# Remapping the projection PSUM banks, retiming the last softmax tasks and the gate step, and splitting the final gate sum over two banks

A Trainium2 kernel in raw Bass, reviewed for correctness before it was run.

## The reference

~~~python
import math
import jax, jax.numpy as jnp
from jax import lax
import numpy as np
D_MODEL = 1024
BATCH = 1
SEQ = 256
DEPTH = 2
CHUNK = 64
Q_BLOCK = 128
SPARSE_Q_BLOCK = 64
D_MIX = D_MODEL
D_A = D_MIX // 2
D_B = D_MIX - D_A
HEAD_DIM = 64
A_HEADS = D_A // HEAD_DIM
B_HEADS = D_B // (2 * HEAD_DIM)
B_VDIM = 2 * HEAD_DIM
IDX_HEADS = 4
IDX_DIM = 64
TOPK_MAX = 256
ROPE_THETA = 500000.0
ROT_DIM = HEAD_DIM // 4
EPS = 1e-6
D_PLE = 256
NEG_INF = -1e30
D_IN = 3 * D_A + IDX_HEADS * IDX_DIM + IDX_DIM + IDX_HEADS + D_A + 4 * D_B
kernel_name = "hybrid_dsa_diffattn_sandwich_ple"
def _rmsnorm(x, g):
    x32 = x.astype(jnp.float32)
    y = x32 * lax.rsqrt(jnp.mean(x32 * x32, axis=-1, keepdims=True) + EPS)
    return (y * g.astype(jnp.float32)).astype(x.dtype)
def _rope_tables(seq, dtype):
    pos = jnp.arange(seq, dtype=jnp.float32)
    inv = ROPE_THETA ** (-jnp.arange(0, ROT_DIM, 2, dtype=jnp.float32) / ROT_DIM)
    ang = pos[:, None] * inv[None, :]
    return jnp.cos(ang).astype(dtype), jnp.sin(ang).astype(dtype)
def _partial_rope(x, cos, sin):
    half = ROT_DIM // 2
    x1 = x[..., :half]
    x2 = x[..., half:ROT_DIM]
    c = cos[None, :, None, :]
    s = sin[None, :, None, :]
    return jnp.concatenate([x1 * c - x2 * s, x2 * c + x1 * s, x[..., ROT_DIM:]], axis=-1)
def _to_blocks(a, blk):
    b, s = a.shape[:2]
    return a.reshape((b, s // blk, blk) + a.shape[2:]).swapaxes(0, 1)
def _from_blocks(a):
    nb, b, blk = a.shape[:3]
    return a.swapaxes(0, 1).reshape((b, nb * blk) + a.shape[3:])
def _split_in(z):
    sizes = (D_A, D_A, D_A, IDX_HEADS * IDX_DIM, IDX_DIM, IDX_HEADS, D_A,
             B_HEADS * 2 * HEAD_DIM, B_HEADS * 2 * HEAD_DIM, B_HEADS * B_VDIM, D_B)
    offs = [int(o) for o in np.cumsum(sizes)[:-1]]
    return jnp.split(z, offs, axis=-1)
def _dsa_attention(q, k, v, qi, ki, wi, top_k):
    seq = q.shape[1]
    spos = jnp.arange(seq, dtype=jnp.int32)
    ki32 = ki.astype(jnp.float32)
    def block(args):
        qb, qib, wib, tpos = args
        limit = (tpos // CHUNK + 1) * CHUNK
        dots = jnp.einsum('bqhd,bsd->bqhs', qib.astype(jnp.float32), ki32) * (IDX_DIM ** -0.5)
        iscore = jnp.einsum('bqhs,bqh->bqs', jax.nn.relu(dots), wib.astype(jnp.float32))
        adm = spos[None, :] < limit[:, None]
        iscore = jnp.where(adm[None], iscore, -jnp.inf)
        _, idx = lax.top_k(iscore, top_k)
        valid = idx < limit[None, :, None]
        kg = jax.vmap(lambda kk, ii: kk[ii])(k, idx)
        vg = jax.vmap(lambda vv, ii: vv[ii])(v, idx)
        logits = jnp.einsum('bqhd,bqkhd->bhqk', qb, kg).astype(jnp.float32) * (HEAD_DIM ** -0.5)
        logits = jnp.where(valid[:, None], logits, NEG_INF)
        probs = jax.nn.softmax(logits, axis=-1).astype(v.dtype)
        return jnp.einsum('bhqk,bqkhd->bqhd', probs, vg)
    out = lax.map(block, (_to_blocks(q, SPARSE_Q_BLOCK), _to_blocks(qi, SPARSE_Q_BLOCK),
                          _to_blocks(wi, SPARSE_Q_BLOCK), spos.reshape(-1, SPARSE_Q_BLOCK)))
    out = _from_blocks(out)
    return out.reshape(out.shape[0], seq, -1)
def _diff_attention(q, k, v, lam, lam_init, sub_g):
    seq = q.shape[1]
    spos = jnp.arange(seq, dtype=jnp.int32)
    schunk = spos // CHUNK
    def block(args):
        qb, tpos = args
        allowed = schunk[None, :] <= (tpos // CHUNK)[:, None]
        logits = jnp.einsum('bqhcd,bshcd->bchqs', qb, k).astype(jnp.float32) * (HEAD_DIM ** -0.5)
        logits = jnp.where(allowed, logits, NEG_INF)
        probs = jax.nn.softmax(logits, axis=-1)
        attn = (probs[:, 0] - lam * probs[:, 1]).astype(v.dtype)
        return jnp.einsum('bhqs,bshe->bqhe', attn, v)
    out = _from_blocks(lax.map(block, (_to_blocks(q, Q_BLOCK), spos.reshape(-1, Q_BLOCK))))
    out = _rmsnorm(out, sub_g) * (1.0 - lam_init)
    return out.reshape(out.shape[0], seq, -1)
def setup_inputs(seed: int = 0) -> dict:
    key = jax.random.key(seed)
    ks = jax.random.split(key, 14)
    f32 = jnp.float32
    def nrm(k, shape, scale):
        return jax.random.normal(k, shape, f32) * scale
    return {
        "x": nrm(ks[0], (BATCH, SEQ, D_MODEL), 1.0),
        "p": nrm(ks[1], (DEPTH, BATCH, SEQ, D_PLE), 1.0),
        "pre_norm_g": 1.0 + nrm(ks[2], (DEPTH, D_MODEL), 0.02),
        "w_in": nrm(ks[3], (DEPTH, D_MODEL, D_IN), D_MODEL ** -0.5),
        "w_out": nrm(ks[4], (DEPTH, D_MIX, D_MODEL), D_MIX ** -0.5),
        "post_norm_g": 1.0 + nrm(ks[5], (DEPTH, D_MODEL), 0.02),
        "lambda_q1": nrm(ks[6], (DEPTH, HEAD_DIM), 0.1),
        "lambda_k1": nrm(ks[7], (DEPTH, HEAD_DIM), 0.1),
        "lambda_q2": nrm(ks[8], (DEPTH, HEAD_DIM), 0.1),
        "lambda_k2": nrm(ks[9], (DEPTH, HEAD_DIM), 0.1),
        "subln_g": 1.0 + nrm(ks[10], (DEPTH, B_VDIM), 0.02),
        "w_ple_gate": nrm(ks[11], (DEPTH, D_MODEL, D_MODEL), D_MODEL ** -0.5),
        "w_ple_proj": nrm(ks[12], (DEPTH, D_PLE, D_MODEL), D_PLE ** -0.5),
        "ple_norm_g": 1.0 + nrm(ks[13], (DEPTH, D_MODEL), 0.02),
    }
def reference(x, p, pre_norm_g, w_in, w_out, post_norm_g, lambda_q1, lambda_k1, lambda_q2,
              lambda_k2, subln_g, w_ple_gate, w_ple_proj, ple_norm_g):
    bsz, seq, _ = x.shape
    top_k = min(TOPK_MAX, seq // 4)
    cos, sin = _rope_tables(seq, x.dtype)
    for i in range(DEPTH):
        h = _rmsnorm(x, pre_norm_g[i])
        z = h @ w_in[i]
        qa, ka, va, qi, ki, wi, ga, qb, kb, vb, gb = _split_in(z)
        qa = _partial_rope(qa.reshape(bsz, seq, A_HEADS, HEAD_DIM), cos, sin)
        ka = _partial_rope(ka.reshape(bsz, seq, A_HEADS, HEAD_DIM), cos, sin)
        va = va.reshape(bsz, seq, A_HEADS, HEAD_DIM)
        qi = _partial_rope(qi.reshape(bsz, seq, IDX_HEADS, IDX_DIM), cos, sin)
        ki = _partial_rope(ki[:, :, None, :], cos, sin)[:, :, 0, :]
        wi = wi * (IDX_HEADS ** -0.5)
        oa = _dsa_attention(qa, ka, va, qi, ki, wi, top_k)
        qb = _partial_rope(qb.reshape(bsz, seq, B_HEADS * 2, HEAD_DIM), cos, sin).reshape(bsz, seq, B_HEADS, 2, HEAD_DIM)
        kb = _partial_rope(kb.reshape(bsz, seq, B_HEADS * 2, HEAD_DIM), cos, sin).reshape(bsz, seq, B_HEADS, 2, HEAD_DIM)
        vb = vb.reshape(bsz, seq, B_HEADS, B_VDIM)
        lam_init = 0.8 - 0.6 * math.exp(-0.3 * i)
        lam = (jnp.exp(jnp.sum(lambda_q1[i].astype(jnp.float32) * lambda_k1[i].astype(jnp.float32)))
               - jnp.exp(jnp.sum(lambda_q2[i].astype(jnp.float32) * lambda_k2[i].astype(jnp.float32)))
               + lam_init)
        ob = _diff_attention(qb, kb, vb, lam, lam_init, subln_g[i])
        y = jnp.concatenate([oa * jax.nn.silu(ga), ob * jax.nn.silu(gb)], axis=-1) @ w_out[i]
        x = x + _rmsnorm(y, post_norm_g[i])
        gate = jax.nn.sigmoid(x @ w_ple_gate[i])
        e = (p[i] @ w_ple_proj[i]) * gate
        x = x + _rmsnorm(e, ple_norm_g[i])
    return x
_drawn_inputs = setup_inputs
def setup_inputs(seed=0):
    import zlib
    import numpy as np
    out = dict(_drawn_inputs(seed))
    spreads = {}
    factors = {}
    for name, (base, spread) in spreads.items():
        noise = np.random.default_rng([zlib.crc32(name.encode()), seed]).standard_normal(out[name].shape)
        drawn = base * np.exp(spread * noise) if base else spread * noise
        out[name] = __import__('jax').numpy.asarray(drawn.astype(out[name].dtype))
    for name, factor in factors.items():
        out[name] = (out[name] * factor).astype(out[name].dtype)
    return out
~~~

## The kernel before

This version passed the check below.

Parts that the change does not touch are left out, as marked.

~~~python
import math
from contextlib import ExitStack
import concourse.bass as bass
from concourse import mybir
DEPTH, SEQ, D_MODEL, D_PLE = 2, 256, 1024, 256
P = 128
NB = SEQ // P
KT = D_MODEL // P
HEAD = 64
CHUNK = 64
TOPK = min(256, SEQ // 4)
D_HALF = D_MODEL // 2
A_HEADS, B_HEADS, IDX_HEADS = 8, 4, 4
ROT = HEAD // 4
EPS = 1e-6
NEG = -1e30
INADMISSIBLE = -1e38
TAKEN = -3e38
IDX_W = IDX_HEADS * HEAD + HEAD + IDX_HEADS
N = 512
_sizes = [D_HALF, D_HALF, D_HALF, IDX_HEADS * HEAD, HEAD, IDX_HEADS, D_HALF, D_HALF, D_HALF, D_HALF, D_HALF]
_off = [sum(_sizes[:i]) for i in range(len(_sizes))]
COL = dict(QA=_off[0], KA=_off[1], VA=_off[2], IDX=_off[3], GA=_off[6], QB=_off[7], KB=_off[8], VB=_off[9],
           GB=_off[10])
KU = 2
IN_CHUNKS = ["IDX", "QB", "KB", "VB", "QA", "KA", "VA", "GB", "GA"]
UNITS = [("PLE", n, 0, KU, N) for n in range(2)]
for _c in IN_CHUNKS:
    UNITS += [(_c, 0, k, KU, IDX_W if _c == "IDX" else N) for k in range(0, KT, KU)]
WO_K = [4, 6, 0, 2]
for _c in ("WO", "WG"):
    UNITS += [(_c, n, k, KU, N) for n in range(2) for k in (WO_K if _c == "WO" else range(0, KT, KU))]
U = len(UNITS)
FIRST = {}
for _i, _u in enumerate(UNITS):
    FIRST.setdefault(_u[0], _i)
FIRST_OF = {}
for _i, _u in enumerate(UNITS):
    FIRST_OF.setdefault((_u[0], _u[1]), _i)
LAST_OF = {(_u[0], _u[1]): _i for _i, _u in enumerate(UNITS)}
UQ = KT // KU
B0_ORDER = [("PLE", 0), ("PLE", 1)] + [(c, 0) for c in IN_CHUNKS] + [("WO", 0), ("WO", 1), ("WG", 0), ("WG", 1)]
RAW_SLOTS, SLOTS = 5, 10
LENT = range(RAW_SLOTS, RAW_SLOTS + 6)
START = 10
HOLD = 2
LEAD, PACE = 8, 1.75
WARM = 4
UE = KU * N
PLACE = dict(
    lam=15,
    QB=[5, 3],
    KB=[9, 12],
    QA=[25, 29],
    KA=[32, 37],
    S=[12, 15, 18, 34, 42, 44],
    E=[13, 16, 24, 36, 43, 44],
    R=[16, 16, 19, 19, 24, 24, 40, 43, 44, 44, 44, 45],
    PT=[19, 23, 26, 40, 41, 45, 46, 50, 51],
    PV=[20, 25, 28, 42, 52, 52],
    glu=46,
    hv=[21, 27],
    hn=[23, 29],
    topk=[[0, 0, 2, 6, 6, 7, 10, 11], [12, 24, 24, 25, 26, 26, 27, 31]],
    y=[51, 52, 53])
S_WITH = {1: 2, 4: 5}
def layer_steps(L):
    out = []
    def mms(chunk, order, side):
        for i, (u, b) in enumerate(order):
            out.append(("mm", FIRST[chunk] + u, b))
            out.extend(side.get(i, ()))
    both = [(u, b) for u in range(UQ) for b in range(NB)]
    one = lambda b, n=UQ: [(u, b) for u in range(n)]
    ple = [(n, b) for n in range(2) for b in range(NB)]
    t8 = lambda src, b: [("t8", src, b, 0), ("t8", src, b, 1)]
    y8 = lambda b, half: [("t8", "y", b, half)]
    if L == 0:
        i0 = FIRST["IDX"]
        out += [("g8",), ("pT", 0), ("gb", 0), ("wh", 0), ("plo",), ("h0",), ("wl", 0), ("wh", 1), ("mm", 0, 0),
                ("mm", 0, 1), ("gb", 1), ("wl", 1), ("sq", 0), ("hh", 1, 0), ("var", 0), ("sq", 1), ("pow", 0),
                ("hh", 1, 1), ("nrm", 0, 0), ("wh", i0), ("var", 1), ("pow", 1), ("tp", 0, 0), ("nrm", 0, 1),
                ("emb", 0, 0), ("mm", 1, 0), ("wl", i0), ("ta", 0, 0), ("mm", 1, 1)]
        out += [("wh", i0 + 1), ("tp", 0, 1), ("tl", 0, 0), ("hi", i0, 0), ("ta", 0, 1), ("nrm", 1, 0),
                ("hi", i0 + 1, 0), ("lo", i0, 0), ("wh", i0 + 2), ("mm", i0, 0), ("nrm", 1, 1), ("tp", 1, 0),
                ("wh", i0 + 3), ("lo", i0 + 1, 0), ("tl", 0, 1), ("hi", i0 + 2, 0), ("emb", 0, 1), ("hi", i0 + 3, 0),
                ("wl", i0 + 1), ("tp", 1, 1), ("ta", 1, 0), ("lo", i0 + 2, 0), ("wl", i0 + 2), ("ta", 1, 1),
                ("lo", i0 + 3, 0), ("hi", i0, 1), ("wh", i0 + 4), ("mm", i0 + 1, 0), ("tl", 1, 0), ("hi", i0 + 1, 1),
                ("hi", i0 + 2, 1), ("tl", 1, 1), ("hi", i0 + 3, 1), ("emb", 1, 0), ("lo", i0, 1), ("wl", i0 + 3),
                ("emb", 1, 1), ("mm", i0, 1), ("mm", i0 + 2, 0), ("wh", i0 + 5), ("lo", i0 + 1, 1), ("wl", i0 + 4),
                ("lo", i0 + 2, 1), ("mm", i0 + 1, 1), ("mm", i0 + 3, 0), ("lo", i0 + 3, 1), ("wl", i0 + 5),
                ("mm", i0 + 2, 1), ("wh", i0 + 6), ("mm", i0 + 3, 1), ("wl", i0 + 6)]
        mms("QB", both, {0: [("wh", i0 + 7)], 1: [("wl", i0 + 7)], 3: [("TI", 0)], 5: [("TI", 1)], 7: [("D",)]})
    else:
        out += [("ple0", 1, 1, L - 1)]
        mms("PLE", ple, {0: t8("h", 0) + [("psq", 1, 1, L - 1), ("ple1", 1, L - 1)], 2: [("pre", 1, L)]})
        mms("IDX", one(0), {})
        mms("QB", one(0), {1: t8("h", 1), 3: [("TI", 0)]})
        mms("IDX", one(1), {})
        mms("QB", one(1), {2: [("TI", 1)], 3: [("D",)]})
    mid = [[] for _ in range(7 * len(both))]
    placed = [(PLACE["lam"], ("lam",)), (PLACE["glu"], ("glu", 0))]
    for kind in ("S", "E", "R", "PT", "PV"):
        placed += [(i, (kind, n)) for n, i in enumerate(PLACE[kind])]
    for kind in ("hv", "hn"):
        placed += [(i, (kind, b)) for b, i in enumerate(PLACE[kind])]
    for chunk in ("QB", "KB", "QA", "KA"):
        placed += [(i, ("T", chunk, b)) for b, i in enumerate(PLACE[chunk])]
    for b in range(NB):
        placed += [(i, ("topk", b, r)) for r, i in enumerate(PLACE["topk"][b])]
    placed += [(PLACE["y"][0], ("t8", "y", 0, 1)), (PLACE["y"][1], ("t8", "y", 0, 0)), (PLACE["y"][2], ("ylo", 0))]
    rank = {"glu": 0, "PV": 1, "PT": 2, "T": 3, "S": 4, "E": 5, "hv": 6, "hn": 7, "R": 8, "topk": 9,
            "lam": 10, "t8": 11, "ylo": 12}
    for i, step in sorted(placed, key=lambda q: (q[0], 4.5 if q[1] == ("PV", 3) else rank[q[1][0]], q[1][1:])):
        mid[i].append(step)
    for c, chunk in enumerate(["KB", "VB", "QA", "KA", "VA", "GB"]):
        mms(chunk, one(0) + one(1), dict(enumerate(mid[c * len(both):(c + 1) * len(both)])))
    mms("GA", one(0) + one(1), dict(enumerate(mid[6 * len(both):])))
    mixed = [(u, 0) for u in (0, 1, 2, 3, 4)] + [(u, 1) for u in (0, 1)] + [(u, 0) for u in (5, 6, 7)] \
        + [(u, 1) for u in (2, 3, 4, 5, 6, 7)]
    mms("WO", mixed, {0: y8(1, 1), 3: y8(1, 0), 4: [("ylo", 1), ("post0", 0, 0)], 10: [("post0", 0, 1)], 11: [("post1", 0), ("post0", 1, 0)],
                      14: t8("x", 0) + ([("pT", L + 1)] if L + 1 < DEPTH else [])})
    mms("WG", mixed, {0: [("post0", 1, 1)], 1: [("post1", 1)], 3: t8("x", 1), 4: [("ple0", 0, 0, L), ("psq", 0, 0, L)],
                      10: [("ple0", 0, 1, L), ("psq", 0, 1, L)], 11: [("ple1", 0, L), ("ple0", 1, 0, L)],
                      12: ([("pre", 0, L + 1)] if L + 1 < DEPTH else []) + [("psq", 1, 0, L)]})
    if L + 1 == DEPTH:
        out += [("last", 0), ("last", 1), ("last", 2)]
    return out
def all_steps():
    steps = [(L, s) for L in range(DEPTH) for s in layer_steps(L)]
    pieces = [pos for pos, (L, s) in enumerate(steps) if s[0] == "mm"]
    first_use, last_use = {}, {}
    held = set()
    for i, pos in enumerate(pieces):
        L, (_, u, b) = steps[pos]
        first_use.setdefault(L * U + u, i)
        last_use[L * U + u] = i
        if L and u < 2 and i - first_use[L * U] < HOLD:
            held.add(i)
    latest = {}
    for g in reversed(range(DEPTH * U)):
        latest[g] = min(first_use[g] - LEAD, latest.get(g + 1, 10 ** 6) - PACE)
    high, low = [[] for _ in steps], [[] for _ in steps]
    at = 0
    for g in range(DEPTH * U):
        if g < START:
            pos, pos_low = steps.index((0, ("wh", g))), steps.index((0, ("wl", g)))
        else:
            at = max(at + 1, int(latest[g]), last_use[g - SLOTS] + 1)
            while at in held:
                at += 1
# ... lines 152 to 157 left out
def build(nc, x, p, pre_norm_g, w_in, w_out, post_norm_g, lambda_q1, lambda_k1, lambda_q2, lambda_k2, subln_g,
          w_ple_gate, w_ple_proj, ple_norm_g, rope, out):
    fp32, f32r, bf16 = mybir.dt.float32, mybir.dt.float32r, mybir.dt.bfloat16
    ALU, ACT, AX = mybir.AluOpType, mybir.ActivationFunctionType, mybir.AxisListType
    STEPS, HIGH, LOW = all_steps()
    ctx = ExitStack()
    with ctx:
        def sb(name, shape, dt=fp32):
            return ctx.enter_context(nc.sbuf_tensor(name, shape, dt))
        def sem(name):
            return ctx.enter_context(nc.semaphore(name))
# ... lines 169 to 223 left out
        proj = [ctx.enter_context(nc.psum_tensor(f"proj{i}", [P, N], fp32)) for i in range(4)]
        sc = [ctx.enter_context(nc.psum_tensor(f"sc{i}", [P, N], fp32)) for i in range(2)]
        tr = ctx.enter_context(nc.psum_tensor("tr", [P, N], fp32))
        pv = ctx.enter_context(nc.psum_tensor("pv", [P, N], fp32))
        g_pre = [tr, pv]
        raw_in = [sem(f"raw_in{i}") for i in range(RAW_SLOTS)]
        first_in = [sem(f"first_in{g}") for g in LENT]
# ... lines 231 to 234 left out
        x_in = [sem(f"x_in{b}") for b in range(NB)]
        p_in = [sem(f"p_in{L}") for L in range(DEPTH)]
        gpre_in = [sem(f"gpre_in{L}") for L in range(DEPTH)]
        g8_in, g8_tr, g8_done, gb_done = (sem(n) for n in ("g8_in", "g8_tr", "g8_done", "gb_done"))
        rope_in, gpost_in, gple_in, small_in = (sem(n) for n in ("rope_in", "gpost_in", "gple_in", "small_in"))
# ... lines 240 to 245 left out
        ptr_done, p_hi_done, p_lo_done = sem("ptr_done"), sem("p_hi_done"), sem("p_lo_done")
        ple_out = sem("ple_out")
        idx_out, z_out, v_out = sem("idx_out"), sem("z_out"), sem("v_out")
        rope_idx, rope_z = sem("rope_idx"), sem("rope_z")
        tr_done, tr_out = sem("tr_done"), sem("tr_out")
        qk_hi_done = sem("qk_hi_done")
        dots_done, relu_done, score_done = sem("dots_done"), sem("relu_done"), sem("score_done")
        mask_done = sem("mask_done")
        s_done, max_done, exp_done, mix_done = (sem(n) for n in ("s_done", "max_done", "exp_done", "mix_done"))
        rec_done = sem("rec_done")
        pv_done, pv_out = sem("pv_done"), sem("pv_out")
        sqh_done, varh_done, rstdh_done = sem("sqh_done"), sem("varh_done"), sem("rstdh_done")
        sig_done, glu_done, y_done = sem("sig_done"), sem("glu_done"), sem("y_done")
        gate_done, ya_done = sem("gate_done"), sem("ya_done")
        wo_scaled, wg_sig, e_done = sem("wo_scaled"), sem("wg_sig"), sem("e_done")
        lam_sum, lam_exp, lam_done = sem("lam_sum"), sem("lam_exp"), sem("lam_done")
        dve_chain, pool_chain = sem("dve_chain"), sem("pool_chain")
        eg_done, stored = sem("eg_done"), sem("stored")
        lent = {g: t for g, t in zip(LENT, [g_ple[:, :], e_g[1], e_g[0],
                                            probs[:, 0:2, :].rearrange("p a n -> p (a n)"),
                                            probs[:, 2:4, :].rearrange("p a n -> p (a n)"), g_norm[:, :]])}
        def raw_turn(g):
            return divmod(g if g < RAW_SLOTS else g - len(LENT), RAW_SLOTS)
        def landing(g, width):
            return (lent[g] if g in LENT else raw[:, raw_turn(g)[1], :])[:, 0:width]
        def landed(g):
            turn, slot = raw_turn(g)
            return (first_in[g - RAW_SLOTS], 16) if g in LENT else (raw_in[slot], 16 * (turn + 1))
        def h_index(L, b, half):
            return 2 * b + half + 1 if L == 0 else 2 * L + 2 + b + 1
        def bank_of(chunk, n, b, L=1):
            if chunk == "PLE":
                return 2 * (n if L == 0 else 1 - n) + b
            if chunk in ("WO", "WG"):
                return (2 if b == 0 else 0) + n
            return 2 + b if chunk == "QB" else b
        def wait_sum(eng, L, chunk, n, b):
            if b == 0:
                eng.wait_ge(b0_done, L * len(B0_ORDER) + B0_ORDER.index((chunk, n)) + 1)
            else:
                eng.wait_ge(unit_used, L * U + LAST_OF[chunk, n] + 1)
        Z_ORDER = ["QB", "KB", "QA", "KA"]
        def z_view(chunk, b):
            half = Z_ORDER.index(chunk) % 2
            return work[:, b, half * N:(half + 1) * N]
        tr_steps = [s for s in layer_steps(0) if s[0] in ("TI", "T", "PT")]
        TRN = len(tr_steps)
        QK_WHOLE = [("QB", 0), ("QA", 0)]
        QK_SPLIT = [s[1:] for s in tr_steps if s[0] == "T" and s[1:] not in QK_WHOLE]
        def tr_index(L, s):
            return L * TRN + tr_steps.index(s) + 1
        def s_task(i):
            g, r = divmod(i, 6)
            if r < 2:
                return g, 0, list(range(r, 8, 2)), P
            q, odd = divmod(r - 2, 2)
            return g, 1, [4 * q + odd, 4 * q + odd + 2], SEQ
        def pt_task(n):
            if n < 3:
                si = [0, 2, 4][n]
                _, b, maps, keys = s_task(si)
                return 0, b, [(m // 2, kt, si, j * keys + kt * P)
                              for j, m in enumerate(maps) for kt in range(b + 1)]
            if n < 5:
                return 1, 0, [(h, 0, 6 + h % 2, h // 2 * P) for h in range(4 * (n - 3), 4 * (n - 2))]
            q, j = divmod(n - 5, 2)
            return 1, 1, [(4 * q + 2 * j + odd, kt, 8 + 2 * q + odd, j * SEQ + kt * P)
                          for kt in range(2) for odd in range(2)]
        PT_OF_S = {}
        for n_ in range(9):
            for _, _, s_, _ in pt_task(n_)[2]:
                PT_OF_S[s_] = n_
        PV_TASKS = [[0], [1], [2], [3, 4], [5, 6], [7, 8]]
        PV_OF_PT = {n: m for m, members in enumerate(PV_TASKS) for n in members}
        PV_GROUP = [(0, 0, [0]), (0, 1, [1, 2]), (1, 0, [3]), (1, 1, [4, 5])]
        def s_bank(i):
            return proj[2 + i % 2] if i // 2 in S_WITH.values() else sc[i % 2]
        def pt_slot(n):
            return kT[:, :, :] if n == 8 else pT[:, n % 3, :, :]
        T8_BASE = dict(h=0, y=4, x=8)
        def t8_index(kind, b, half):
            return T8_BASE[kind] + 2 * b + (1 - half if kind == "y" else half)
        NQ = N // 2
        tail_ssq = ssq[:, 1, 1, :]
        def tail_cols(q, tile):
            return tile[:, 1, N + q * NQ:N + (q + 1) * NQ]
        def dots_of(b, odd):
            return [tr, pv][odd][:, 0:2 * P] if b == 0 else sc[odd][:, :]
        block = ctx.enter_context(nc.Block())
        @block.sync
        def _(sp):
            def load_x(b):
                sp.dma_start(resid[:, b, :], x[0, b * P:(b + 1) * P, :]).then_inc(x_in[b], 16)
            sp.dma_start(p_raw[:, :, :], p[0, 0].rearrange("(b p) d -> p b d", p=P)).then_inc(p_in[0], 16)
            for g in range(DEPTH * U):
                L, u = divmod(g, U)
                chunk, n, k0, nk, cols = UNITS[u]
                if chunk == "PLE":
                    src = w_ple_proj[L, :, n * N:(n + 1) * N]
                elif chunk == "WO":
                    src = w_out[L, k0 * P:(k0 + nk) * P, n * N:(n + 1) * N]
                elif chunk == "WG":
                    src = w_ple_gate[L, k0 * P:(k0 + nk) * P, n * N:(n + 1) * N]
                else:
                    src = w_in[L, k0 * P:(k0 + nk) * P, COL[chunk]:COL[chunk] + cols]
                if g > LENT[-1]:
                    sp.wait_ge(lo_done, g - RAW_SLOTS + 1 if raw_turn(g)[0] > 1 else raw_turn(g)[1] + 1)
                sp.dma_start(landing(g, nk * cols).rearrange("p (k n) -> p k n", k=nk),
                             src.rearrange("(k p) n -> p k n", p=P)).then_inc(landed(g)[0], 16)
                if g == 1:
# ... lines 356 to 359 left out
            for i in range(2 * NB):
                b, n = divmod(i, 2)
                sp.wait_ge(x2_done, (DEPTH - 1) * 4 + i + 1)
                sp.dma_start(out[0, b * P:(b + 1) * P, n * N:(n + 1) * N], resid[:, b, n * N:(n + 1) * N])\
                    .then_inc(stored, 16)
# ... lines 365 to 457 left out
        def _(act):
# ... lines 459 to 463 left out
            def emb_copy(L, n, b):
                wait_sum(act, L, "PLE", n, b)
                if L > 0:
                    act.wait_ge(e_done, (L - 1) * 4 + 2 * b + n + 1)
                copy(emb[:, b, n * N:(n + 1) * N], proj[bank_of("PLE", n, b, L)][:, :]).then_inc(ple_out, 1)
            def gate_sigmoid(L, chunk, b):
                if chunk == "GA":
                    act.wait_ge(y_done, L * 2 + b + 1)
                elif L > 0:
                    act.wait_ge(t8_done, (L - 1) * 12 + t8_index("y", b, 0) + 1)
                nc.scalar.activation(gate[:, b, :], proj[bank_of(chunk, 0, b)][:, :], ACT.Sigmoid).then_inc(sig_done, 1)
            act.dma_start(g8[:, :], pre_norm_g[0, :].rearrange("(k p) -> k p", p=P)).then_inc(g8_in, 16)
            act.wait_ge(const_done, 2)
            copy(lam_e[:, :], minus_half[:, 0:2])
            for pos, (L, s) in enumerate(STEPS):
                for g in HIGH[pos]:
                    nk, cols = UNITS[g % U][3:]
                    act.wait_ge(*landed(g))
                    if g == 0:
                        copy(w_hi[:, 0, 0:N], landing(0, N)).then_inc(half_hi, 1)
                        copy(w_hi[:, 0, N:UE], landing(0, UE)[:, N:UE]).then_inc(hi_done, 1)
                        continue
                    if g >= SLOTS:
                        act.wait_ge(unit_used, g - SLOTS + 1)
                    copy(w_hi[:, g % SLOTS, 0:nk * cols], landing(g, nk * cols)).then_inc(hi_done, 1)
                kind = s[0]
                if kind == "mm":
# ... lines 491 to 577 left out
                elif kind == "PT":
                    n = s[1]
                    act.wait_ge(tr_done, tr_index(L, s))
                    if 3 <= n < 8:
                        act.wait_ge(pv_done, L * 6 + PV_OF_PT[n - 3] + 1)
                    copy(pt_slot(n).rearrange("p t q -> p (t q)"), tr[:, :]).then_inc(tr_out, 1)
                elif kind == "PV":
                    for g, b, members in PV_GROUP:
                        if g == 0 and s[1] == members[-1]:
                            act.wait_ge(pv_done, L * 6 + members[-1] + 1)
                            act.wait_ge(mix_done, L * 3 + (1 if b == 0 else 3))
# ... lines 589 to 592 left out
                            last.then_inc(sqh_done, 1)
                        elif g == 1 and s[1] == members[-1]:
                            act.wait_ge(pv_done, L * 6 + members[-1] + 1)
                            copy(y_mix[1][b], pv[:, :].rearrange("p (j t) -> p j t", j=4)).then_inc(pv_out, 1)
                elif kind == "post0":
                    b, n = s[1:]
                    wait_sum(act, L, "WO", n, b)
                    if b == 1:
                        act.wait_ge(sq_done[1], L * 4 + n + 1)
                    nc.scalar.activation(gate[:, n, :], proj[bank_of("WO", n, b)][:, :], ACT.Square,
                                         scale=D_MODEL ** -0.5, accum_out=ssq[:, 1, b, n:n + 1]).then_inc(sq_done[1], 1)
                elif kind == "ple0":
                    b, n, M = s[1:]
                    wait_sum(act, M, "WG", n, b)
                    half = work[:, b, n * N:(n + 1) * N]
                    nc.scalar.activation(half, proj[bank_of("WG", n, b)][:, :], ACT.Sigmoid).then_inc(wg_sig, 1)
                elif kind == "psq":
                    b, n, M = s[1:]
                    half = work[:, b, n * N:(n + 1) * N]
                    act.wait_ge(e_done, M * 4 + 2 * b + n + 1)
                    if 2 * b + n:
                        act.wait_ge(sq_done[2], M * 4 + 2 * b + n)
                    nc.scalar.activation(gate[:, 1, :], half, ACT.Square, scale=D_MODEL ** -0.5,
                                         accum_out=ssq[:, 2, b, n:n + 1]).then_inc(sq_done[2], 1)
                elif kind == "last" and s[1] == 0:
                    wait_sum(act, L, "WG", 1, 1)
                    for q in range(2):
                        nc.scalar.activation(tail_cols(q, work), proj[bank_of("WG", 1, 1)][:, q * NQ:(q + 1) * NQ],
                                             ACT.Sigmoid).then_inc(wg_sig, 1)
                elif kind == "last" and s[1] == 1:
                    act.wait_ge(sq_done[2], L * 4 + 3)
                    for q in range(2):
                        act.wait_ge(e_done, L * 4 + 4 + q)
                        nc.scalar.activation(gate[:, 1, q * NQ:(q + 1) * NQ], tail_cols(q, work), ACT.Square,
                                             scale=D_MODEL ** -0.5, accum_out=tail_ssq[:, q:q + 1])\
                            .then_inc(sq_done[2], 1)
                elif kind == "lam":
                    act.wait_ge(lam_sum, L + 1)
                    nc.scalar.activation(lam_e[:, :], lam_s[:, :], ACT.Exp).then_inc(lam_exp, 1)
        @block.vector
        def _(dve):
            chain = [0]
            def link(ins):
                chain[0] += 1
# ... lines 637 to 655 left out
            for pos, (L, s) in enumerate(STEPS):
# ... lines 657 to 663 left out
                if kind in ("mm", "glu"):
# ... lines 665 to 671 left out
                    nc.vector.tensor_tensor(gate[:, b, :], proj[bank_of(chunk, n, b)][:, :], gate[:, b, :], ALU.mult)\
                        .then_inc(glu_done, 1)
                    dve.wait_ge(glu_done, i)
                    if g == 0:
                        dve.wait_ge(pv_out, L * 4 + b + 1)
# ... lines 677 to 853 left out
                elif kind == "ple0":
                    b, n, M = s[1:]
                    half = work[:, b, n * N:(n + 1) * N]
                    dve.wait_ge(wg_sig, M * 4 + 2 * b + n + 1)
                    nc.vector.tensor_tensor(half, half, emb[:, b, n * N:(n + 1) * N], ALU.mult).then_inc(e_done, 1)
                    dve.wait_ge(e_done, M * 4 + 2 * b + n + 1)
# ... lines 860 to 862 left out
                elif kind == "last" and s[1] == 0:
                    dve.wait_ge(sq_done[2], L * 4 + 3)
                    nc.vector.tensor_scalar(var[:, 1, 1:2], ssq[:, 2, 1, 0:1], EPS, None, ALU.add)
                    for q in range(2):
                        dve.wait_ge(wg_sig, L * 4 + 4 + q)
                        nc.vector.tensor_tensor(tail_cols(q, work), tail_cols(q, work), tail_cols(q, emb), ALU.mult)\
                            .then_inc(e_done, 1)
                elif kind == "last":
                    q = s[1] - 1
                    if q == 0:
                        dve.wait_ge(e_done, L * 4 + 5)
                    nc.vector.tensor_tensor(e_g[1][:, N + q * NQ:N + (q + 1) * NQ], tail_cols(q, work),
                                            g_ple[:, N + q * NQ:N + (q + 1) * NQ], ALU.mult).then_inc(eg_done, 1)
                    if q == 0:
                        dve.wait_ge(sq_done[2], L * 4 + 5)
                        nc.vector.tensor_scalar(var[:, 2, 1:2], tail_ssq[:, 0:1], tail_ssq[:, 1:2], var[:, 1, 1:2],
                                                ALU.add, ALU.add).then_inc(var_done[2], 1)
                        continue
                    dve.wait_ge(rstd_done[2], L * 2 + 2)
                    dve.wait_ge(eg_done, 2)
                    for n in range(2):
                        cols = slice(n * N, (n + 1) * N)
                        nc.vector.scalar_tensor_tensor(resid[:, 1, cols], e_g[1][:, cols], rstd[:, 2, 1:2],
                                                       resid[:, 1, cols], ALU.mult, ALU.add).then_inc(x2_done, 1)
                elif kind == "ple1":
                    b, M = s[1:]
                    add_eps(2, M, b, 2)
                    dve.wait_ge(rstd_done[2], M * 2 + b + 1)
                    for n in range(2):
                        cols = slice(n * N, (n + 1) * N)
                        nc.vector.scalar_tensor_tensor(resid[:, b, cols], e_g[b][:, cols], rstd[:, 2, b:b + 1],
                                                       resid[:, b, cols], ALU.mult, ALU.add).then_inc(x2_done, 1)
        @block.tensor
        def _(pe):
            def wait_bank(L, chunk, n, b):
                prev = L - 1
                if chunk == "PLE":
                    if L > 0:
                        pe.wait_ge(wg_sig, prev * 4 + (1 if n == 0 else 3) + b)
                elif chunk == "IDX":
                    pe.wait_ge(ple_out, L * 4 + (2 if L else 0) + b + 1)
                elif chunk == "QB":
                    pe.wait_ge(ple_out, L * 4 + (0 if L else 2) + b + 1)
                elif chunk == "KB":
                    pe.wait_ge(idx_out, L * 2 + b + 1)
                elif chunk == "VB":
                    pe.wait_ge(z_out, L * 8 + 2 + b + 1)
                elif chunk == "QA":
                    pe.wait_ge(v_out, L * 4 + b + 1)
                elif chunk == "KA":
                    pe.wait_ge(z_out, L * 8 + 4 + b + 1)
                elif chunk == "VA":
                    pe.wait_ge(z_out, L * 8 + 6 + b + 1)
                elif chunk == "GB":
                    pe.wait_ge(v_out, L * 4 + 2 + b + 1)
                elif chunk == "GA":
                    pe.wait_ge(glu_done, L * 4 + b + 1)
                elif chunk == "WO" and b == 0:
                    pe.wait_ge(max_done, L * 12 + 12)
                elif chunk == "WO":
                    pe.wait_ge(glu_done, L * 4 + 2 + n + 1)
                else:
                    pe.wait_ge(wo_scaled, L * 4 + 2 * b + n + 1)
            def wait_tr(L, s):
                i = tr_index(L, s)
                if i > 1:
                    pe.wait_ge(tr_out, i - 1)
            def opening_bank(u, b):
                chunk, n, k0, nk, cols = UNITS[u]
                return proj[bank_of(chunk, n, b, 0)][:, 0:cols]
            def high_part(u, b):
                chunk, n, k0, nk, cols = UNITS[u]
                pe.wait_ge(hi_done, u + 1)
                if chunk == "PLE":
                    pe.wait_ge(p_hi_done, 1)
                else:
                    pe.wait_ge(at_hi, t8_index("h", b, k0 // 4) + 1)
                for k in range(nk):
                    nc.tensor.matmul(opening_bank(u, b), (p_hi if chunk == "PLE" else act_hi)[:, b, k0 + k, :],
                                     w_hi[:, u, k * cols:(k + 1) * cols], start=(u == FIRST_OF[chunk, n] and k == 0),
                                     stop=False)
            def rest_part(u, b):
                chunk, n, k0, nk, cols = UNITS[u]
                if chunk == "PLE":
                    pe.wait_ge(p_lo_done, 1)
                else:
                    pe.wait_ge(at_lo, t8_index("h", b, k0 // 4) + 1)
                for k in range(nk):
                    nc.tensor.matmul(opening_bank(u, b), (p_lo if chunk == "PLE" else act_lo)[:, b, k0 + k, :],
                                     w_hi[:, u, k * cols:(k + 1) * cols], start=False, stop=False)
            def logits(L, n, g, b, keys):
                for j in range(N // keys):
                    for part in range(1 if b == 0 else 3):
                        for odd in range(2):
                            m = s_task(2 * n + odd)[2][j]
                            rows = slice(odd * HEAD, (odd + 1) * HEAD)
                            if b == 0:
                                q, k = qT[g][rows, m // 2, 0:P], kT[rows, m // 2, :]
# ... lines 961 to 966 left out
                            if end and j == N // keys - 1:
                                ins.then_inc(s_done, 1)
            def low_part(u, b, src_hi):
                chunk, n, k0, nk, cols = UNITS[u]
                ps = proj[bank_of(chunk, n, b, 0)][:, 0:cols]
                pe.wait_ge(lo_done, u + 1)
                for k in range(nk):
                    last = nc.tensor.matmul(ps, src_hi[:, b, k0 + k, :], w_lo[:, u, k * cols:(k + 1) * cols],
                                            start=False, stop=(u == LAST_OF[chunk, n] and k == nk - 1))
                return last
            pe.wait_ge(const_done, 1)
            for i in range(WARM):
                nc.tensor.matmul(sc[0][:, 0:P], ident[:, :], ident[:, :], start=True, stop=True)
            for pos, (L, s) in enumerate(STEPS):
                kind = s[0]
                if kind == "mm":
                    u, b = s[1:]
                    g = L * U + u
                    chunk, n, k0, nk, cols = UNITS[u]
                    ps = proj[bank_of(chunk, n, b, L)][:, 0:cols]
                    first_u = u == FIRST_OF[chunk, n]
                    if L == 0 and chunk in ("PLE", "IDX"):
                        last = low_part(u, b, p_hi if chunk == "PLE" else act_hi)
                        if b == 1:
                            last.then_inc(unit_used, 1)
                        elif u == LAST_OF[chunk, n]:
                            last.then_inc(b0_done, 1)
                        continue
                    if first_u:
                        wait_bank(L, chunk, n, b)
                    pe.wait_ge(lo_done, g + 1)
                    if chunk == "PLE":
                        pe.wait_ge(p_lo_done, L + 1)
                        src_hi, src_lo = p_hi, p_lo
                    else:
                        src = "y" if chunk == "WO" else "x" if chunk == "WG" else "h"
                        pe.wait_ge(at_lo, L * 12 + t8_index(src, b, k0 // 4) + 1)
                        src_hi, src_lo = act_hi, act_lo
                    for k in range(nk):
                        hi = w_hi[:, g % SLOTS, k * cols:(k + 1) * cols]
                        lo = w_lo[:, g % SLOTS, k * cols:(k + 1) * cols]
                        last_k = u == LAST_OF[chunk, n] and k == nk - 1
                        nc.tensor.matmul(ps, src_hi[:, b, k0 + k, :], hi, start=(first_u and k == 0), stop=False)
                        nc.tensor.matmul(ps, src_hi[:, b, k0 + k, :], lo, start=False, stop=False)
                        last = nc.tensor.matmul(ps, src_lo[:, b, k0 + k, :], hi, start=False, stop=last_k)
                    if b == 1:
                        last.then_inc(unit_used, 1)
                    elif last_k:
                        last.then_inc(b0_done, 1)
                elif kind == "h0":
                    pe.wait_ge(p_hi_done, 1)
                    for k in range(KU):
                        pe.wait_ge(*((half_hi, 1) if k == 0 else (hi_done, 1)))
                        for b in range(NB):
                            nc.tensor.matmul(opening_bank(0, b), p_hi[:, b, k, :], w_hi[:, 0, k * N:(k + 1) * N],
                                             start=(k == 0), stop=False)
                    for b in range(NB):
                        rest_part(0, b)
                elif kind == "hh":
                    high_part(s[1], s[2])
                    rest_part(s[1], s[2])
                elif kind == "hi":
                    if s[1] == FIRST["IDX"]:
                        wait_bank(0, "IDX", 0, s[2])
                    high_part(s[1], s[2])
                elif kind == "lo":
                    rest_part(s[1], s[2])
                elif kind == "tp":
# ... lines 1035 to 1038 left out
                    for j in range(4):
                        k = 4 * half + j
                        last = nc.tensor.transpose(sc[half][:, j * P:(j + 1) * P], work[:, b, k * P:(k + 1) * P],
                                                   ident[:, :])
                    last.then_inc(t8_done, 1)
                elif kind == "g8":
                    pe.wait_ge(g8_in, 16)
                    nc.tensor.transpose(sc[0][:, 0:KT], g8[:, :], ident[0:KT, 0:KT]).then_inc(g8_tr, 1)
                elif kind == "gb":
                    half = s[1]
# ... lines 1049 to 1174 left out
_INS = ["x", "p", "pre_norm_g", "w_in", "w_out", "post_norm_g", "lambda_q1", "lambda_k1", "lambda_q2", "lambda_k2",
        "subln_g", "w_ple_gate", "w_ple_proj", "ple_norm_g"]
def kernel(**inputs):
# ... lines 1178 to 1183 left out
    for name in _INS:
        a = _np.ascontiguousarray(inputs[name])
        arrays[f"in_{name}_dram"] = a
        args.append(nc.dram_tensor(f"in_{name}_dram", a.shape, _mybir.dt.from_np(a.dtype), kind="ExternalInput").ap())
# ... lines 1188 to 1192 left out
    args.append(nc.dram_tensor("rope_dram", table.shape, _mybir.dt.float32, kind="ExternalInput").ap())
    args.append(nc.dram_tensor("out_0_dram", (1, SEQ, D_MODEL), _mybir.dt.float32, kind="ExternalOutput").ap())
# ... lines 1195 to 1198 left out
~~~

## The change

GA moves to PSUM banks 2 and 3, so it no longer waits for the GB gate product to leave banks 0 and 1. WO, WG and PLE are renumbered so that each sum follows its bank's previous user directly. The last attention logits and exponentials move slightly earlier because GA now depends on them, and the first GB gate step moves one place later. In the last layer the final WG block is accumulated as two 256-column halves in `proj[3]` and `tr`, so the first sigmoid can start while the second half is still on the TensorEngine.

~~~diff
--- before.py
+++ after.py
@@ -52,14 +52,14 @@
     QB=[5, 3],
     KB=[9, 12],
     QA=[25, 29],
     KA=[32, 37],
-    S=[12, 15, 18, 34, 42, 44],
-    E=[13, 16, 24, 36, 43, 44],
+    S=[12, 15, 18, 34, 42, 43],
+    E=[13, 16, 24, 36, 42, 43],
     R=[16, 16, 19, 19, 24, 24, 40, 43, 44, 44, 44, 45],
     PT=[19, 23, 26, 40, 41, 45, 46, 50, 51],
     PV=[20, 25, 28, 42, 52, 52],
-    glu=46,
+    glu=47,
     hv=[21, 27],
     hn=[23, 29],
     topk=[[0, 0, 2, 6, 6, 7, 10, 11], [12, 24, 24, 25, 26, 26, 27, 31]],
     y=[51, 52, 53])
@@ -110,9 +110,9 @@
         placed += [(i, ("topk", b, r)) for r, i in enumerate(PLACE["topk"][b])]
     placed += [(PLACE["y"][0], ("t8", "y", 0, 1)), (PLACE["y"][1], ("t8", "y", 0, 0)), (PLACE["y"][2], ("ylo", 0))]
     rank = {"glu": 0, "PV": 1, "PT": 2, "T": 3, "S": 4, "E": 5, "hv": 6, "hn": 7, "R": 8, "topk": 9,
             "lam": 10, "t8": 11, "ylo": 12}
-    for i, step in sorted(placed, key=lambda q: (q[0], 4.5 if q[1] == ("PV", 3) else rank[q[1][0]], q[1][1:])):
+    for i, step in sorted(placed, key=lambda q: (q[0], 5.5 if q[1] == ("PV", 3) else rank[q[1][0]], q[1][1:])):
         mid[i].append(step)
     for c, chunk in enumerate(["KB", "VB", "QA", "KA", "VA", "GB"]):
         mms(chunk, one(0) + one(1), dict(enumerate(mid[c * len(both):(c + 1) * len(both)])))
     mms("GA", one(0) + one(1), dict(enumerate(mid[6 * len(both):])))
@@ -260,8 +260,9 @@
         wo_scaled, wg_sig, e_done = sem("wo_scaled"), sem("wg_sig"), sem("e_done")
         lam_sum, lam_exp, lam_done = sem("lam_sum"), sem("lam_exp"), sem("lam_done")
         dve_chain, pool_chain = sem("dve_chain"), sem("pool_chain")
         eg_done, stored = sem("eg_done"), sem("stored")
+        tail_sum = sem("tail_sum")
         lent = {g: t for g, t in zip(LENT, [g_ple[:, :], e_g[1], e_g[0],
                                             probs[:, 0:2, :].rearrange("p a n -> p (a n)"),
                                             probs[:, 2:4, :].rearrange("p a n -> p (a n)"), g_norm[:, :]])}
         def raw_turn(g):
@@ -274,12 +275,12 @@
         def h_index(L, b, half):
             return 2 * b + half + 1 if L == 0 else 2 * L + 2 + b + 1
         def bank_of(chunk, n, b, L=1):
             if chunk == "PLE":
-                return 2 * (n if L == 0 else 1 - n) + b
+                return 2 * n + b
             if chunk in ("WO", "WG"):
-                return (2 if b == 0 else 0) + n
-            return 2 + b if chunk == "QB" else b
+                return 2 * b + n
+            return 2 + b if chunk in ("QB", "GA") else b
         def wait_sum(eng, L, chunk, n, b):
             if b == 0:
                 eng.wait_ge(b0_done, L * len(B0_ORDER) + B0_ORDER.index((chunk, n)) + 1)
             else:
@@ -326,8 +327,9 @@
         def t8_index(kind, b, half):
             return T8_BASE[kind] + 2 * b + (1 - half if kind == "y" else half)
         NQ = N // 2
         tail_ssq = ssq[:, 1, 1, :]
+        tail_bank = [proj[3], tr]
         def tail_cols(q, tile):
             return tile[:, 1, N + q * NQ:N + (q + 1) * NQ]
         def dots_of(b, odd):
             return [tr, pv][odd][:, 0:2 * P] if b == 0 else sc[odd][:, :]
@@ -614,12 +616,12 @@
                         act.wait_ge(sq_done[2], M * 4 + 2 * b + n)
                     nc.scalar.activation(gate[:, 1, :], half, ACT.Square, scale=D_MODEL ** -0.5,
                                          accum_out=ssq[:, 2, b, n:n + 1]).then_inc(sq_done[2], 1)
                 elif kind == "last" and s[1] == 0:
-                    wait_sum(act, L, "WG", 1, 1)
                     for q in range(2):
-                        nc.scalar.activation(tail_cols(q, work), proj[bank_of("WG", 1, 1)][:, q * NQ:(q + 1) * NQ],
-                                             ACT.Sigmoid).then_inc(wg_sig, 1)
+                        act.wait_ge(tail_sum, q + 1)
+                        nc.scalar.activation(tail_cols(q, work), tail_bank[q][:, 0:NQ], ACT.Sigmoid)\
+                            .then_inc(wg_sig, 1)
                 elif kind == "last" and s[1] == 1:
                     act.wait_ge(sq_done[2], L * 4 + 3)
                     for q in range(2):
                         act.wait_ge(e_done, L * 4 + 4 + q)
@@ -899,11 +901,11 @@
                 if chunk == "PLE":
                     if L > 0:
                         pe.wait_ge(wg_sig, prev * 4 + (1 if n == 0 else 3) + b)
                 elif chunk == "IDX":
-                    pe.wait_ge(ple_out, L * 4 + (2 if L else 0) + b + 1)
+                    pe.wait_ge(ple_out, L * 4 + b + 1)
                 elif chunk == "QB":
-                    pe.wait_ge(ple_out, L * 4 + (0 if L else 2) + b + 1)
+                    pe.wait_ge(ple_out, L * 4 + 2 + b + 1)
                 elif chunk == "KB":
                     pe.wait_ge(idx_out, L * 2 + b + 1)
                 elif chunk == "VB":
                     pe.wait_ge(z_out, L * 8 + 2 + b + 1)
@@ -915,13 +917,11 @@
                     pe.wait_ge(z_out, L * 8 + 6 + b + 1)
                 elif chunk == "GB":
                     pe.wait_ge(v_out, L * 4 + 2 + b + 1)
                 elif chunk == "GA":
-                    pe.wait_ge(glu_done, L * 4 + b + 1)
-                elif chunk == "WO" and b == 0:
                     pe.wait_ge(max_done, L * 12 + 12)
                 elif chunk == "WO":
-                    pe.wait_ge(glu_done, L * 4 + 2 + n + 1)
+                    pe.wait_ge(glu_done, L * 4 + 2 * b + n + 1)
                 else:
                     pe.wait_ge(wo_scaled, L * 4 + 2 * b + n + 1)
             def wait_tr(L, s):
                 i = tr_index(L, s)
@@ -1001,8 +1001,23 @@
                     else:
                         src = "y" if chunk == "WO" else "x" if chunk == "WG" else "h"
                         pe.wait_ge(at_lo, L * 12 + t8_index(src, b, k0 // 4) + 1)
                         src_hi, src_lo = act_hi, act_lo
+                    if (L, chunk, n, b) == (DEPTH - 1, "WG", 1, 1):
+                        for q in range(2):
+                            for k in range(nk):
+                                half = slice(k * cols + q * NQ, k * cols + (q + 1) * NQ)
+                                hi, lo = w_hi[:, g % SLOTS, half], w_lo[:, g % SLOTS, half]
+                                last_k = u == LAST_OF[chunk, n] and k == nk - 1
+                                nc.tensor.matmul(tail_bank[q][:, 0:NQ], src_hi[:, b, k0 + k, :], hi,
+                                                 start=(first_u and k == 0), stop=False)
+                                nc.tensor.matmul(tail_bank[q][:, 0:NQ], src_hi[:, b, k0 + k, :], lo, start=False,
+                                                 stop=False)
+                                last = nc.tensor.matmul(tail_bank[q][:, 0:NQ], src_lo[:, b, k0 + k, :], hi,
+                                                        start=False, stop=last_k)
+                            if last_k:
+                                last.then_inc(tail_sum, 1)
+                        continue
                     for k in range(nk):
                         hi = w_hi[:, g % SLOTS, k * cols:(k + 1) * cols]
                         lo = w_lo[:, g % SLOTS, k * cols:(k + 1) * cols]
                         last_k = u == LAST_OF[chunk, n] and k == nk - 1
~~~

## The check

The check is the build for the chip, then a run in the instruction-level simulator with its race detector on. The run must end, and the outputs must be finite and agree with the reference within bounds. The ways it can end:

A. it passes
B. a data race: two accesses to the same memory (SBUF, PSUM or DRAM) that nothing orders, a PSUM bank conflict among them
C. a semaphore race: a wait that different increments can meet, or an increment or clear that is not ordered with a wait and can change what the wait sees
D. deadlock or hang: instructions wait on each other for ever, whether the build finds the cycle, the simulator stops, or the run times out
E. NaN or inf turns up in an output or on the way
F. wrong values: finite, but they differ from the reference by more than the check allows
G. a read of memory that was never written or still holds another tile's data, or an access out of bounds
H. the build refuses the kernel: no space, an operand or instruction that the hardware rules do not allow, or a check of the builder such as low-precision accumulation
I. the chip stops the program with an error

## The review, before the run

**Bank turnover.** Each new owner is checked against the bank's previous reader.
- GA takes `2 + b`, after logits task 5 (`s_bank(10)` and `s_bank(11)` are `proj[2]` and `proj[3]`). It waits `max_done, L * 12 + 12`, the condition WO b=0 used before for the same banks. If the exponential still reads PSUM, a second order exists. PT 6 (46) waits for the `tr_out` of PT 5 (45), and ScalarE issues that copy after E 5 (43), so GA at 48 comes later.
- WO b=0 takes bank n, last read by the GB product for b=n: `glu_done L*4+n+1`. WO b=1 takes bank 2+n, last read by the GA product for b=n: `L*4+2+n+1`. The formula `L * 4 + 2 * b + n + 1` covers both.
- WG reuses the bank of WO (n, b) and waits for `wo_scaled` at the same index. Safe.
- PLE in layer 1 takes `2n+b`, where WG (n'=b, b'=n) sat. The waits are `wg_sig` 1+b for n=0 and 3+b for n=1. Safe.
- IDX follows PLE n=0 (`ple_out L*4+b+1`) and QB follows n=1 (`L*4+2+b+1`). `ple` is n-major, so the counts match. Layer 0 is unchanged.

**Split tail.**
- Each half has its own bank and its own `start` at `first_u and k == 0`. The slices `k * cols + q * NQ` cover 512 columns exactly once.
- `proj[3]` is released by `wo_scaled >= 8`.
- `tr` was last copied out by PT 8. PV 5 consumes that copy, so the TensorEngine should already have waited for it. The `t8` steps are outside `tr_steps`, which indicates that they do not use `tr`.
- `tail_sum` reaches 1 and then 2, and ScalarE waits for `q + 1`. The bank it reads differs from the one being written. `wg_sig` still reaches L*4+4 and L*4+5.
- The `continue` drops four `unit_used` increments, leaving 104. U is 54, so the largest visible slot wait is 107-10+1 = 98, and the only `wait_sum` on WG (1,1) in this layer was removed. Safe.

**Retimed softmax.** S 4, E 4 and PV 3 at 42, then S 5 and E 5 at 43, keep each producer ahead of its consumer. Tasks 4 and 5 use separate banks.

An order did change. Before, R 7 (43) preceded E 5 (44); now E 5 precedes R 7 at 43. If `probs` has only four slots, tasks 10 and 11 would reuse the slots of 6 and 7, and R 7 might read an overwritten slot. `lent` shows only slots 0 to 3. The slot count and what R reads are not shown.

**Gate step.** This place deserves the least trust. `mms` appends the `mm` and then its side steps.
- At 46, `("glu", 0)` ran before the last GB `mm` for b=1 (47). At 47 it runs after it.
- The vector code handles both kinds under `if kind in ("mm", "glu")`, with one product per step, followed by `dve.wait_ge(glu_done, i)`.
- Suppose that last `mm` triggers the b=1 product and `i` is L*4+2g+b+1. VectorE would then increment to L*4+1 and wait for L*4+2. The b=0 product sits behind that wait in the same stream, so VectorE would hang.
- The lines that choose chunk, b and `i` are not visible, so this is not closed.
- In favour of the move, the new place puts the gate step behind the PT 6 copy, and the placements as a whole look measured.

**Other checks.** Operand types and arithmetic order per output column are unchanged. `tail_sum` has a single incrementing engine. The new 256-column writes are read over exactly the columns written.

The visible waits and counts are all consistent. The two doubts rest on hidden code, and the gate order is the stronger one.

Chances: A 0.52, B 0.10, C 0.04, D 0.21, E 0.01, F 0.08, G 0.01, H 0.02, I 0.01.

Forecast: A

## The result

The version deadlocked.

~~~text
DeadlockException: Deadlock detected!
simulate(): machine quiescent with 12 timeline(s) still parked — deadlock:
  core 0 I-136: parked on SemWait { wait: SyncWait { sync_type: semaphore, id: 112, ant_name: Some("lo_done"), wait_mode: sem_ge_imm, wait_value: Some(41), wait_reg: None }, receive_overhead_ns: 0 }
  core 0 I-1615: parked on SemWait { wait: SyncWait { sync_type: semaphore, id: 173, ant_name: Some("glu_done"), wait_mode: sem_ge_imm, wait_value: Some(2), wait_reg: None }, receive_overhead_ns: 11 }
  core 0 I-3102: parked on SemWait { wait: SyncWait { sync_type: semaphore, id: 174, ant_name: Some("y_done"), wait_mode: sem_ge_imm, wait_value: Some(1), wait_reg: None }, receive_overhead_ns: 12 }
  core 0 I-371: parked on SemWait { wait: SyncWait { sync_type: semaphore, id: 135, ant_name: Some("var_done1"), wait_mode: sem_ge_imm, wait_value: Some(1), wait_reg: None }, receive_overhead_ns: 35 }
  core 0 I-373: parked on DeviceAcquire { device: Engine { engine: Pool, component: WAIT_STAGE }, role: OTHER, parts: DeviceParts { mask: 65535, mode: 0 } }
  core 0 I-375: parked on DeviceAcquire { device: Engine { engine: Pool, component: WAIT_STAGE }, role: OTHER, parts: DeviceParts { mask: 65535, mode: 0 } }
  core 0 I-774: parked on SemWait { wait: SyncWait { sync_type: semaphore, id: 174, ant_name: Some("y_done"), wait_mode: sem_ge_imm, wait_value: Some(1), wait_reg: None }, receive_overhead_ns: 8 }
  core 0 I-776: parked on DeviceAcquire { device: Engine { engine: Activation, component: WAIT_STAGE }, role: OTHER, parts: DeviceParts { mask: 65535, mode: 0 } }
  core 0 I-778: parked on DeviceAcquire { device: Engine { engine: Activation, component: WAIT_STAGE }, role: OTHER, parts: DeviceParts { mask: 65535, mode: 0 } }
  core 0 I-780: parked on DeviceAcquire { device: Engine { engine: Activation, component: WAIT_STAGE }, role: OTHER, parts: DeviceParts { mask: 65535, mode: 0 } }
  core 0 I-782: parked on DeviceAcquire { device: Engine { engine: Activation, component: WAIT_STAGE }, role: OTHER, parts: DeviceParts { mask: 65535, mode: 0 } }
  core 0 I-784: parked on DeviceAcquire { device: Engine { engine: Activation, component: WAIT_STAGE }, role: OTHER, parts: DeviceParts { mask: 65535, mode: 0 } }
  Core 0: DVE waits for an instruction of its own.
  Core 0: DVE is stuck at I-1615 (EventSemaphore, just before kernel.py:679): glu_done (Sem173) is 1 and must be >= 2. DVE I-1618 (TensorTensor, kernel.py:674) would add 1, but comes 2 instructions after this wait, on the same engine; 6 more instructions would add to it.
[cut]
~~~

## The repair

A later version passed the same check. Against the failing version:

~~~diff
--- before.py
+++ after.py
@@ -52,19 +52,19 @@
     QB=[5, 3],
     KB=[9, 12],
     QA=[25, 29],
     KA=[32, 37],
     S=[12, 15, 18, 34, 42, 43],
     E=[13, 16, 24, 36, 42, 43],
     R=[16, 16, 19, 19, 24, 24, 40, 43, 44, 44, 44, 45],
     PT=[19, 23, 26, 40, 41, 45, 46, 50, 51],
     PV=[20, 25, 28, 42, 52, 52],
-    glu=47,
+    glu=46,
     hv=[21, 27],
     hn=[23, 29],
     topk=[[0, 0, 2, 6, 6, 7, 10, 11], [12, 24, 24, 25, 26, 26, 27, 31]],
     y=[51, 52, 53])
 S_WITH = {1: 2, 4: 5}
 def layer_steps(L):
     out = []
     def mms(chunk, order, side):
         for i, (u, b) in enumerate(order):
~~~

## Why

**The fault.** The line is `glu=47,` in `PLACE`. It moves the step `("glu", 0)`, which is the gate product of block 0 for GB.

GB is the sixth chunk in `enumerate(["KB", "VB", "QA", "KA", "VA", "GB"])`, so it owns side places 40 to 47. Its order is `one(0) + one(1)`, so places 44 to 47 hold the four matmul units of block 1. `mms` appends the `mm` first and then `out.extend(side.get(i, ()))`. A side step at 46 therefore precedes GB's last block-1 `mm`, and one at 47 follows it.

VectorE handles both kinds in one branch, `if kind in ("mm", "glu")`. That branch multiplies, increments `glu_done` by one, and then runs `dve.wait_ge(glu_done, i)`. By the message, the target is tied to the product's identity, not to how many have run. WO waits for `glu_done` at `L * 4 + 2 * b + n + 1`, and its b=0 sums follow GB in bank n, so GB's two products own counts 1 and 2 of layer 0.

**Order of events.** On VectorE, in code order:
1. The last GB block-1 `mm` step issues the product of block 1. `glu_done` goes from 0 to 1.
2. In the same branch, the waiter I-1615 asks for `glu_done >= 2`.
3. Two instructions later, on the same engine, stands the holder I-1618, a TensorTensor at kernel.py:674. That is the product of `("glu", 0)`.

The waiter stands before the holder in one in-order stream, so VectorE waits for itself. The message says exactly this: "glu_done (Sem173) is 1 and must be >= 2". Its count agrees too. Four products in each of two layers make 8 increments: one done, I-1618, and "6 more instructions".

**The other parked lines.** They fit as followers.
- I-774 wants `y_done >= 1`, which matches `gate_sigmoid` for GA with L=0, b=0. Five further lines queue at ScalarE's wait stage. I-3102 wants the same count; its engine is not named.
- I-136 wants `lo_done >= 41`. This matches the weight load g=45, since 45 - 5 + 1 = 41.
- Pool sits behind `var_done1`.

The increments of these three semaphores are in lines left out, so the path back to VectorE is inferred.

**The repair.** Its only changed line is `glu=46,`. The block-0 product is again issued before the last block-1 `mm`. `glu_done` reaches 1 and then 2, and each wait follows its own increment. This cures the fault: the order now agrees with the numbering that the visible waits on `glu_done` use.

Dropping the VectorE wait instead (not run) would leave the numbering wrong. Count 1 would then stand for block 1's product, while WO with b=0 and n=0 takes it as the release of bank 0.

**What has nothing to do with it.** The repaired version keeps the bank renumbering, the new GA, WO, IDX and QB waits, the split tail with `tail_sum`, the earlier S and E places, and rank 5.5 for PV 3. It passes, so these together are not enough to cause the deadlock.

**Not settled.** The lines that choose chunk, b and `i` are left out. That the block-1 product hangs on GB's last `mm` is read from the message and the one-line repair, not from the code.

## On a chip

It would hang a chip as well: the Trainium skill's page "PSUM — Partial Sum Buffer" says the VectorE queue is strict FIFO, so the product behind the wait could never run to raise `glu_done`. The page "Debugging Trainium Hangs" lists an unsatisfiable semaphore wait as a cause of a kernel hang; no chip run is shown.

## The review in hindsight

The review named the cause exactly and still chose another letter. It wrote that "VectorE would then increment to L*4+1 and wait for L*4+2" and that "The b=0 product sits behind that wait in the same stream", which is the tool's message for layer 0. It then gave D 0.21 and forecast A.

The step that went wrong is "the placements as a whole look measured". That is an impression, not an ordering line. The other reason, that the gate step now stands "behind the PT 6 copy", concerns a ScalarE copy and says nothing about the order of two VectorE products.

The condition that starts the block-1 product was indeed not visible, and that doubt was fair. The visible code still leaned towards D. The schedule has only `("glu", 0)`, so block 1's product must come from an `mm` step. Its sum is ready after GB's last unit, so place 47 is the natural trigger. The `glu_done` waits for WO fix the numbering, with b=0 first. The change reversed the order of the step and that unit, and no line was found that made the reversal safe.

The second doubt, E 5 before R 7, was harmless: the repaired version keeps that order and passes. The bank and `unit_used` counts were accepted by the same run.

## What to carry to other kernels

When a schedule entry moves, list every instruction on each engine that increments the same semaphore, in the new issue order, and compare it with the numbers that the waits assign. An engine that waits on a counter which it alone raises, for a number tied to a block, hangs when a later-numbered block is issued first and its wait stands before the earlier block's increment. Moving a step by one place can cross such a boundary, so check whether side steps come before or after the step they are attached to. A worked-out hang needs a line of code that rules it out, not a belief that the timing was tuned.
